# A change to a kernel

A Trainium2 kernel in raw Bass. Each change is traced through the code before it is run; then its result is given, and at the end why.

## The inputs

From the reference program:

~~~python
D_MODEL = 1024
BATCH = 1
SEQ = 256
DEPTH = 1
GRID_W = 64
CTX_LEN = 256
EPS = 1e-6
POS_BASE = 10000.0
N_MOD = 6
GLA_HEADS = 4
GLA_DK = 64
GLA_DV = 128
GLA_RANK = 16
GLA_GATE_NORM = 16.0
GLA_CHUNK = 64
GLA_QK_W = GLA_HEADS * GLA_DK
GLA_V_W = GLA_HEADS * GLA_DV
HY_WIDTH = D_MODEL - GLA_V_W
HY_ORDER = 2
HY_BANDS = 16
HY_EMB = 2 * HY_BANDS + 1
HY_HIDDEN = 64
HY_SHORT = 3
HY_MIN_DECAY = math.log(1e-2) / 1.5
HY_MAX_DECAY = math.log(1e-2) / 0.3
HY_FILTER_SCALE = 0.02
PROJ_SPLITS = (GLA_QK_W, 2 * GLA_QK_W, 2 * GLA_QK_W + GLA_V_W, 2 * GLA_QK_W + 2 * GLA_V_W,
               2 * GLA_QK_W + 2 * GLA_V_W + GLA_RANK, 2 * GLA_QK_W + 2 * GLA_V_W + 2 * GLA_RANK)
D_IN = 2 * GLA_QK_W + 2 * GLA_V_W + 2 * GLA_RANK + (HY_ORDER + 1) * HY_WIDTH
N_EXPERTS = 16
EC_FACTOR = 2
D_EXPERT = 1024
DEPTH_2 = 2
HEAD_DIM = 64
MLA_HEADS = 8
MLA_Q_RANK = 256
MLA_KV_RANK = 128
MLA_NOPE = 64
MLA_ROPE = 32
MLA_V = 64
DSA_HEADS = 4
IDX_HEADS = 8
IDX_DIM = 32
DIL_HEADS = 4
def setup_inputs(seed=0):
    out = dict(first_inputs(seed))
    for name, value in second_inputs(seed + 1).items():
        if name != "x":
            out[name + "_2"] = value
    return out
def setup_inputs(seed=0):
    import zlib
    import numpy as np
    out = dict(_drawn_inputs(seed))
    spreads = {}
    factors = {'c_ctx': 3.165,
     'norm_mix_g': 3.926,
     'gla_ba_f': 4.954,
     'gla_ba_b': 5.014,
     'gla_norm_g': 6.502,
     'hy_conv_b': 3.17,
     'hy_freq': 5.948,
     'norm_ffn_g': 4.985,
     'mla_q_norm_2': 8.0,
     'mla_kv_norm_2': 6.723,
     'router_group_b_2': 8.0,
     'router_expert_b_2': 8.0}
    for name, (base, spread) in spreads.items():
        noise = np.random.default_rng([zlib.crc32(name.encode()), seed]).standard_normal(out[name].shape)
        drawn = base * np.exp(spread * noise) if base else spread * noise
        out[name] = jnp.asarray(drawn.astype(out[name].dtype))
    for name, factor in factors.items():
        out[name] = (out[name] * factor).astype(out[name].dtype)
    return out
~~~

## The kernel

This version passes the check below. Parts that the changes do not touch are left out, as marked.

~~~python
import numpy as np
import concourse.bass as bass
from concourse import mybir
from contextlib import ExitStack
F32 = mybir.dt.float32
I32 = mybir.dt.int32
ALU = mybir.AluOpType
ACT = mybir.ActivationFunctionType
AX = mybir.AxisListType
NS = 6
N_BLOCKS = 12 + 3 + 3 + 2 + 96 + 2 * (1 + 1 + 1 + 2 + 3 + 2 + 48)
SLOT = 4096
# ... lines 13 to 17 left out
ALPHA = float((2.0 * 2) ** 0.25)
# ... lines 19 to 24 left out
P1, P1N = columns([
    ("ident", 128), ("one", 1), ("iota", 128), ("ln1g", 16), ("ln1b", 16),
    ("ln2g", 16), ("ln2b", 16), ("qn", 4), ("kvn", 2), ("inv", 3), ("rtw", 576), ("rtb", 72), ("iotn", 12),
    ("c2", 16), ("b_ada", 48), ("g_mix", 8), ("g_ffn", 8), ("g_fin", 8),
    ("g_gla", 1), ("cw0", 12), ("cw1", 12), ("cw2", 12), ("cb", 12), ("hbias", 8),
    ("hb1", 1), ("hb2", 1), ("hfreq", 1), ("w_rt", 128), ("w_ab", 256), ("wa_f", 256), ("wa_b", 256),
    ("w1", 64), ("w2", 64), ("zT", 256), ("UF", 128), ("UB", 128), ("sel2", 2),
])
P2, P2N = columns([
    ("caus", 384), ("dil", 1152), ("Rh", 128), ("Ri", 128), ("Rm", 96), ("rep96", 96), ("rep96r", 96),
    ("rep128", 128), ("rep128r", 128), ("hm", 4),
# ... lines 36 to 41 stand in the diff
    with ctx:
        A = ctx.enter_context(nc.sbuf_tensor("A", [128, 53200], F32))
        PS = ctx.enter_context(nc.psum_tensor("PS", [128, 8, 512], F32))
        names = ["pe", "dve", "act", "pool", "sp"]
        sems = {n: ctx.enter_context(nc.semaphore("s_" + n)) for n in names}
        for i in range(NS):
            sems[f"ring{i}"] = ctx.enter_context(nc.semaphore(f"s_ring{i}"))
        for n in ["in0", "in1", "in2", "in3", "in4", "out"]:
            sems[n] = ctx.enter_context(nc.semaphore("s_" + n))
        for l in range(2):
            for n in ["pe", "dve", "act", "gu", "dn"]:
# ... lines 53 to 57 left out
        def put(e, fn, *after, inc=True, sem=None, by=1):
# ... lines 59 to 63 left out
            if inc:
                count[s] += by
            queue[e].append((waits, fn, (s, by) if inc else None))
# ... lines 67 to 78 left out
        def pe(fn, *after, inc=True):
            work[0] += 0.4
            return put("pe", fn, *after, inc=inc)
        def dve(fn, *after):
            return put("dve", fn, *after)
# ... lines 84 to 90 left out
        def V(off, *dims):
            n = int(np.prod(dims))
            ap = A[:, off:off + n]
            if len(dims) == 1:
                return ap
            ls = "abcd"[:len(dims)]
            return ap.rearrange(f"p ({' '.join(ls)}) -> p {' '.join(ls)}", **dict(zip(ls, dims)))
        top = [NS * SLOT]
# ... lines 99 to 103 left out
        H = V(alloc(2048), 8, 256)
        M = V(alloc(2048), 8, 256)
# ... lines 106 to 110 left out
        ARENA = top[0]
        ARENA2 = o1 + P1["c2"][0]
        def p1(name, *dims):
            at, n = P1[name]
            return V(o1 + at, *(dims or (n,)))
        ident = p1("ident")
        ring_free = [[] for _ in range(n_blocks + NS)]
        ring_at = [0]
        def weights(key, n=SLOT):
            i = ring_at[0]
            used.append(key)
            ring_at[0] += 1
            s = i % NS
            free = ring_free[i - NS] if i >= NS else []
            assert i < NS or free, i
            t = put("sp", lambda g: g.dma_start(V(s * SLOT, SLOT)[:, 0:n], ring_d[i, :, 0:n]),
                    free, sem=f"ring{s}", by=16)
            return V(s * SLOT, SLOT), t, i
        def done_with(i, token):
            ring_free[i] = [token]
        bank_free = [[] for _ in range(8)]
        bank_at = [0]
        bank_open = set()
        def bank():
            assert len(bank_open) < 8
            while bank_at[0] % 8 in bank_open:
                bank_at[0] += 1
            b = bank_at[0] % 8
            bank_at[0] += 1
            bank_open.add(b)
            return b, PS[:, b, :], bank_free[b]
        def free(b, *tokens):
            bank_free[b] = list(tokens)
            bank_open.discard(b)
        def group(out, pairs, *after, start=True):
            for n, (l, r) in enumerate(pairs):
                last = n == len(pairs) - 1
                t = pe(lambda g, l=l, r=r, n=n, last=last: g.matmul(out, l, r, start=start and n == 0, stop=last),
                       *(after if n == 0 else ()), inc=last)
            return t
        def tr(out, in_, *after, inc=True):
            k = in_.shape[0]
            return pe(lambda g: g.transpose(out, in_, ident[0:k, 0:k]), *after, inc=inc)
        def copy(e, out, in_, *after):
            if e == "act":
                return act(lambda g: g.activation(out, in_, ACT.Copy), *after)
            return put(e, lambda g: g.tensor_copy(out, in_), *after)
        def tt(out, a, b, op, *after, e="dve"):
            return put(e, lambda g: g.tensor_tensor(out, a, b, op), *after)
        def ts(out, a, s1, s2, op0, op1, *after, e="dve"):
            if s2 is None:
                return put(e, lambda g: g.tensor_scalar(out, a, s1, None, op0), *after)
            return put(e, lambda g: g.tensor_scalar(out, a, s1, s2, op0, op1), *after)
        def stt(out, a, s, b, op0, op1, *after):
            return dve(lambda g: g.scalar_tensor_tensor(out=out, in0=a, scalar=s, in1=b, op0=op0, op1=op1), *after)
        def fn(out, in_, f, *after, scale=1.0, bias=0.0, accum=None):
            if accum is None:
                return act(lambda g: g.activation(out, in_, f, bias=bias, scale=scale), *after)
            return act(lambda g: g.activation(out, in_, f, bias=bias, scale=scale, accum_out=accum), *after)
        def recip(out, in_, *after):
            return dve(lambda g: g.reciprocal(out, in_), *after)
        def red(out, in_, op, *after, negate=False):
            return dve(lambda g: g.tensor_reduce(out=out, in_=in_, op=op, axis=AX.X, negate=negate), *after)
        def bc(ap, shape):
            return ap.to_broadcast(shape)
# ... lines 176 to 182 left out
        t_ctx = put("act", lambda g: g.dma_start(M, cT_d.rearrange("p (k t) -> p k t", k=8)), sem="in3", by=16)
# ... lines 184 to 252 left out
        b, ps, fr = bank()
# ... lines 254 to 258 left out
        b, ps, fr = bank()
# ... lines 260 to 265 left out
        for ti in range(2):
# ... lines 267 to 298 left out
        for blk in range(12):
            w, tw, i = weights(("ada", blk))
            wv = w.rearrange("p (k n) -> p k n", k=8)
# ... lines 302 to 316 left out
        b, ps = bm, psm
# ... lines 318 to 332 left out
        YS = V(oF + PF["CB"][0], 4, 512)
# ... lines 334 to 336 left out
        for blk in range(3):
            w, tw, i = weights(("hy", blk))
            wv = w.rearrange("p (k n) -> p k n", k=8)
# ... lines 340 to 351 left out
        for o in range(2):
# ... lines 353 to 373 left out
            tg = tt(YS[0:1, 0, :], Ur[0:1, 0, :], Kr[0:1, 0, :], ALU.mult, te)
            th = tt(YS[0:1, 2, :], Ui[0:1, 0, :], Ki[0:1, 0, :], ALU.mult, tf)
# ... lines 376 to 393 left out
        offs = [ARENA]
        def al(n, *dims):
            offs[0] += n
            assert offs[0] <= 53200, offs[0]
            return V(offs[0] - n, *dims)
# ... lines 399 to 425 left out
        w, tw, iqk = weights(("qk",))
        wv = w.rearrange("p (k n) -> p k n", k=8)
# ... lines 428 to 441 left out
        w, tw, iv = weights(("v",))
        wv = w.rearrange("p (k n) -> p k n", k=8)
        for s, (h, th) in enumerate(srcs):
# ... lines 445 to 451 left out
        w, tw, ig = weights(("g",))
        wv = w.rearrange("p (k n) -> p k n", k=8)
# ... lines 454 to 466 left out
        for s in (1, 0):
            h, th = srcs[s]
            is_x = s == 0
            for d in range(2):
# ... lines 471 to 482 left out
                t2 = ts(la, z, 0.0, None, ALU.min, None, t_abs, t_prev)
# ... lines 484 to 574 left out
        b, ps, fr = bank()
# ... lines 576 to 589 left out
        def project_add(key, src, t_src, scal):
            for half in range(2):
                w, tw, i = weights((*key, half))
                wv = w.rearrange("p (k n) -> p k n", k=8)
# ... lines 594 to 603 left out
        fence = now()
        offs[0] = ARENA
        XS = al(4096, 8, 512)
        HT = al(2048, 2, 1024)
        PM = al(1024, 2, 16, 32)
# ... lines 609 to 612 left out
        SIL = [al(512, 512) for _ in range(2)]
        AF = al(32, 2, 16)
        AE = al(32, 2, 16)
        AT = al(256, 256)
        SEL = al(256, 256)
        POS = al(256, 256)
        PT_ = al(32, 2, 16)
# ... lines 620 to 623 left out
        for ti in range(2):
# ... lines 625 to 631 left out
        b, ps, fr = bank()
        w_rt = p1("w_rt", 8, 16)
        for ti in range(2):
# ... lines 635 to 643 left out
        b, ps, fr = bank()
        for ti in range(2):
# ... lines 646 to 654 left out
        t_on = dve(lambda g: g.memset(AT[0:16, :], 1.0), t)
        t = dve(lambda g: g.tensor_tensor_scan(POS[0:16, :], AT[0:16, :], SEL[0:16, :], 0.0, ALU.mult, ALU.add), t_on)
        t = tt(POS[0:16, :], POS[0:16, :], SEL[0:16, :], ALU.mult, t)
        b, ps, fr = bank()
        for ti in range(2):
# ... lines 660 to 663 left out
        for ti in range(2):
            tq = tt(PM[:, ti, :, :], bc(PT_[:, ti, :].rearrange("p (e o) -> p e o", o=1), [128, 16, 32]),
# ... lines 666 to 668 left out
        for d in range(8):
            b, ps, fr = bank()
            tm = group(ps, [(HT[:, ti, d * 128:(d + 1) * 128], PM[:, ti, :, :].rearrange("p e j -> p (e j)")) for ti in range(2)], fr, tpm, t_htt)
            t_xs = copy(("act", "dve")[d % 2], XS[:, d, :], ps, tm)
# ... lines 673 to 675 left out
        t_xs = [t_xs0, t_xs]
# ... lines 677 to 685 left out
        for q in range(4):
            for half in range(2):
                gu = []
                for mat in range(2):
                    b, ps, fr = bank()
                    ws = [weights((("w_gate", "w_up")[mat], 4 * q + e, half)) for e in range(4)]
                    for k in range(8):
                        for e in range(4):
                            w, tw, i = ws[e]
                            wk = w.rearrange("p (k n) -> p k n", k=8)[:, k, :]
                            c = (4 * q + e) * 32
                            tm = pe(lambda g, ps=ps, e=e, k=k, c=c, wk=wk: g.matmul(
                                ps[32 * e:32 * e + 32, :], XS[:, k, c:c + 32], wk, start=k == 0, stop=k == 7),
                                fr, tw, t_xs, inc=k == 7 and e == 3)
# ... lines 700 to 702 left out
                S = SIL[half]
# ... lines 704 to 713 left out
            for half in range(2):
                b, ps, fr = bank()
                ws = [weights(("w_down", 4 * q + e, half)) for e in range(4)]
                for k in range(8):
                    for e in range(4):
                        w, tw, i = ws[e]
                        wk = w.rearrange("p (k n) -> p k n", k=8)[:, k, :]
                        tm = pe(lambda g, ps=ps, e=e, k=k, wk=wk: g.matmul(
                            ps[32 * e:32 * e + 32, :], HIDT[:, k, 32 * e:32 * e + 32], wk, start=k == 0, stop=k == 7),
                            fr, tw, t_h2, inc=k == 7 and e == 3)
# ... lines 724 to 738 left out
        fence = now()
        offs[0] = ARENA2
# ... lines 741 to 743 left out
        t_p2 = put("act", lambda g: g.dma_start(V(o2, P2N), p2_d), fence, sem="in4", by=16)
        TB = al(1536, 3, 2, 256)
# ... lines 746 to 749 left out
        tp = put("act", lambda g: g.dma_start(posi, bass.AP(tensor=pos_d.tensor, offset=pos_d.offset, ap=[[0, 128], [1, 256]])),
                 fence, sem="in4", by=16)
# ... lines 752 to 764 left out
        for l in range(2):
            offs[0] = arena2
            fence = now()
            CQo = offs[0]
            CQ = al(512, 2, 256)
            CKV = al(256, 1, 256)
            KPE = al(256, 256)
            KI = al(256, 256)
            BK = al(256, 256)
            QM, KM = H, M
# ... lines 775 to 795 left out
            def rotate(dst, raw, R, tab, *after):
# ... lines 797 to 802 left out
                t2 = tt(dst, raw, TB[0:k, tab, 0, :], ALU.mult, tm, t_tab, fence)
# ... lines 804 to 865 left out
            def half(e):
# ... lines 867 to 888 left out
            def mla():
                w, tw, i = weights(("A", l))
                wv = w.rearrange("p (k n) -> p k n", k=8)
# ... lines 892 to 898 left out
                t_kpe, _ = col(448, 32, KPE[0:32, :], "act")
                res["ki"], _ = col(480, 32, KI[0:32, :], "dve")
                yield
                t1, _ = col(0, 128, CQ[:, 0, :], "act")
                yield
                t2, _ = col(128, 128, CQ[:, 1, :], "dve")
# ... lines 905 to 915 left out
                w, tw, i = weights(("u", l), 2560)
# ... lines 917 to 924 left out
                t2 = tt(raw[64:96, :], ps[64:96, 0:256], TB[64:96, 2, 0, :], ALU.mult, tb, t_tab, rf)
# ... lines 926 to 938 left out
                for h in range(8):
                    t_qm, _ = yield from rotated([(wq[:, k, h, :], CQ[:, k, :]) for k in range(2)], 96, QM[0:96, h, :], p2("Rm")[0:96, :], 2,
# ... lines 941 to 951 left out
            def selected():
                w, tw, i = weights(("C", l))
                wv = w.rearrange("p (k n) -> p k n", k=8)
# ... lines 955 to 971 left out
                t2 = tt(raw, ps[:, 0:256], TB[:, 1, 0, :], ALU.mult, tb, rf, t_tab)
                free(b, t2)
                t_ki = tt(KI, raw, tmp, ALU.add, t1, t2)
                tmps["free"][n] = raws["free"][n2] = [t_ki]
                yield
                for blk, wd in ((1, 328), (0, 512)):
                    w, tw, i = weights(("V", l, blk), 8 * wd)
                    wv = w[:, 0:8 * wd].rearrange("p (k n) -> p k n", k=8)
                    for ti in range(2):
                        b, ps, fr = bank()
                        tm = group(ps[:, 0:wd], [(X[:, k, ti * 128:(ti + 1) * 128], wv[:, k, :]) for k in range(8)], fr, tw, t_x)
                        t = copy("act", VC[:, ti, blk * 512:blk * 512 + wd], ps[:, 0:wd], tm, fence)
# ... lines 984 to 987 left out
                    done_with(i, tm)
                res["vc"] = t
                n, raw, rf = take(raws)
                t = copy("dve", raw[0:64, :], BK[0:64, :], res["bk"], rf)
                t = rotate(BK[0:64, :], raw[0:64, :], p2("Rh")[0:64, 0:64], 0, t)
                raws["free"][n] = [t]
                t_bk = copy("dve", BK[64:128, :], BK[0:64, :], t)
                caus = p2("caus")
                wi = VC[:, :, 832:840]
                for ti in range(2):
# ... lines 998 to 1000 left out
                    t_a = fence
                    late = []
                    def add(h, n, rl, t, t_a):
                        if h == 0:
                            t_a = ts(acc, rl, wi[:, ti, 0:1], None, ALU.mult, None, t, res["wi"], t_a)
                        else:
                            t_a = stt(acc, rl, wi[:, ti, h:h + 1], acc, ALU.mult, ALU.add, t, t_a)
                        rls["free"][n] = [t_a]
                        return t_a
                    for h in range(8):
# ... lines 1011 to 1019 left out
                        late.append((h, n, rl, t))
                        yield
                    t_a = add(*late.pop(), t_a)
                    t = stt(acc, acc, float(32 ** -0.5 * 8 ** -0.5), caus[:, c0:c0 + nk], ALU.mult, ALU.add, t_a)
                    cur, nxt = acc, SC2[:, c0:c0 + nk]
                    for r in range(8):
                        t = dve(lambda g, cur=cur: g.max(M8, cur), t)
                        t = dve(lambda g, cur=cur, nxt=nxt: g.match_replace(out=nxt, in_to_replace=M8, in_values=cur, imm_value=LOWEST), t, fence)
                        cur = nxt
                        yield
                    t = ts(nxt, nxt, -2e38, NEG, ALU.is_gt, ALU.mult, t)
                    t_dm = tt(DM[:, c0:c0 + nk], nxt, caus[:, c0:c0 + nk], ALU.min, t, fence)
                    yield
                jobs = [(QB[half(h % 2), h // 2, :], BK[half(h % 2), :], DM, 0.125, [VC[:, ti, 768:832] for ti in range(2)],
# ... lines 1034 to 1036 left out
            def dilated():
                dil = p2("dil", 3, 384)
                tq = {}
                for blk in range(3):
                    w, tw, i = weights(("D", l, blk))
                    wv = w.rearrange("p (k n) -> p k n", k=8)
                    for j in range(4):
                        m = blk * 4 + j
                        hp, r6 = divmod(m, 6)
                        dst = (QC, KC)[r6 // 3][:, (r6 % 3) * 2 + hp, :]
                        t, tm = yield from rotated([(wv[:, k, j * 128:(j + 1) * 128], X[:, k, :]) for k in range(8)], 128, dst,
                                        p2("Rh"), 0, tw, t_x)
                        tq[m] = t
                        yield
                    done_with(i, tm)
# ... lines 1052 to 1056 left out
                def head(h):
                    hp, e = divmod(h, 2)
                    ts_ = []
                    base = (h % 2) * 3
                    def score(cfg):
                        ts_.append((yield from scores(pb3, base + cfg, st3, QC[half(e), cfg * 2 + hp, :], KC[half(e), cfg * 2 + hp, :],
                                                      dil[:, cfg, :], 0.125, [tq[6 * hp + cfg], tq[6 * hp + 3 + cfg], res["vc"]])))
                    yield from abreast([score(cfg) for cfg in range(3)], 2)
                    S = st3[:, base:base + 3, :]
                    L = lse[h % 2]
                    t = fn(L[:, 0:3, :], S[:, :, 2:4], ACT.Ln, ts_, tf.get(h - 2, []))
                    yield
                    t = tt(L[:, 0:3, :], L[:, 0:3, :], S[:, :, 0:2], ALU.subtract, t)
                    t = tt(L[:, 3, :], L[:, 0, :], L[:, 1, :], ALU.max, t)
                    t = tt(L[:, 3, :], L[:, 3, :], L[:, 2, :], ALU.max, t)
                    t = tt(L[:, 0:3, :], L[:, 0:3, :], bc(L[:, 3:4, :], [128, 3, 2]), ALU.subtract, t)
# ... lines 1073 to 1076 left out
                    t = tt(L[:, 4:7, :], S[:, :, 2:4], bc(L[:, 3:4, :], [128, 3, 2]), ALU.mult, t)
                    t = recip(L[:, 4:7, :], L[:, 4:7, :], t)
                    tf[h] = [tt(S[:, :, 4:6], L[:, 4:7, :], L[:, 0:3, :], ALU.mult, t)]
# ... lines 1080 to 1084 left out
                    def product(cfg):
                        x = yield from turned(pts[2], pb3, base + cfg, st3, tf[h])
                        hh = cfg * 4 + h
                        ob.append(pv(ps[half(e), 0:256], [VC[:, ti, hh * 64:(hh + 1) * 64] for ti in range(2)], x, cfg == 0, cfg == 2, fr))
                    yield from abreast([product(cfg) for cfg in range(3)], 2)
                    ob[1] += 1
                    if ob[1] == 2:
                        t = copy("dve", O[:, 6 + hp, :], ps[:, 0:256], ob[-1], fence)
                        free(b, t)
                        done.append(t)
                yield from abreast([head(h) for h in range(4)], 1)
            st1, st2 = stats(2), stats(2)
# ... lines 1097 to 1118 stand in the diff
            ONE4 = al(256, 256)
            LG = al(72, 2, 36)
            GH = al(8, 2, 4)
            TMP = al(64, 2, 4, 8)
            LE = al(16, 2, 8)
# ... lines 1124 to 1133 stand in the diff
                tm = group(ps[:, ti * 36:(ti + 1) * 36], [(X[:, k, ti * 128:(ti + 1) * 128], rtw[:, l, k, :]) for k in range(8)], fr, t_x)
            t = tt(LG, ps[:, 0:72].rearrange("p (t e) -> p t e", t=2), bc(p1("rtb", 2, 36)[:, l:l + 1, :], [128, 2, 36]), ALU.add, tm, fence)
            free(b, t)
            sb_ = lambda j: S8[:, j, :]
            col3 = lambda j, n: bc(S8[:, j, :].rearrange("p (t o) -> p t o", o=1), [128, 2, n])
            def one_hot_max(dst, src, n, iota, jm, jk, key, t):
                t = red(sb_(jm), src, ALU.max, t)
                t = tt(dst, src, col3(jm, n), ALU.is_equal, t)
                t = tt(dst, dst, bc(iota, [128, 2, n]), ALU.mult, t)
                t = red(sb_(jk), dst, ALU.max, t)
                return tt(dst, dst, col3(jk, n), ALU.is_equal, t)
            g4 = LG[:, :, 0:4]
            t = one_hot_max(GH, g4, 4, p1("iotn", 1, 12)[:, :, 8:12], 0, 1, None, t)
            t = tt(g4, g4, col3(0, 4), ALU.subtract, t)
            t = fn(g4, g4, ACT.Exp, t)
            t = red(sb_(2), g4, ALU.add, t)
            t_pt2 = recip(sb_(3), sb_(2), t)
            for ti in range(2):
                t = tt(TMP[:, ti, :, :], LG[:, ti, 4:36].rearrange("p (g e) -> p g e", g=4),
                       bc(GH[:, ti, :].rearrange("p (g o) -> p g o", o=1), [128, 4, 8]), ALU.mult, t_pt2)
                t = red(LE[:, ti, :], TMP[:, ti, :, :].rearrange("p g e -> p e g"), ALU.add, t)
            io8 = p1("iotn", 1, 12)[:, :, 0:8]
# ... lines 1156 to 1161 stand in the diff
            t = recip(sb_(11), sb_(10), t)
            t = tt(sb_(11), sb_(11), sb_(3), ALU.mult, t)
            t = tt(sb_(12), sb_(11), sb_(9), ALU.mult, t)
            t = tt(H1, H1, col3(11, 8), ALU.mult, t)
# ... lines 1166 to 1172 stand in the diff
                for q in range(2):
                    b, ps, fr = bank()
                    for j in range(4):
                        tm = tr(ps[:, j * 128:(j + 1) * 128], X[:, q * 4 + j, ti * 128:(ti + 1) * 128], fr, t_x, inc=j == 3)
                    t_xtt = copy("act", XTT[:, ti, q * 512:(q + 1) * 512], ps, tm, fence)
# ... lines 1178 to 1286 stand in the diff
            fence3 = now()
# ... lines 1288 to 1303 stand in the diff
            tpe = fence3
            tdv = fence3
            for e in range(32):
                tw = put("sp", lambda g, n=blk_gu[e]: g.dma_start(XW, ring_d[n, :, :]), fence3, tpe, sem="gu", by=16)
                td = put("sp", lambda g, n=blk_dn[e // 2], c=(e % 2) * 2048: g.dma_start(XD, ring_d[n, :, c:c + 2048]),
                         fence3, tpe, sem="dn", by=16)
                wv = XW.rearrange("p (k n) -> p k n", k=8)
                wd = XD.rearrange("p (f n) -> p f n", f=2)
                for ti in range(2):
                    tm = tr(PS[:, 4, ti * 128:(ti + 1) * 128], bc(GOf[:, ti, e:e + 1], [128, 128]), tg, tpe, tdv)
                tb = copy("dve", GB1, PS[:, 4, 0:256], tm)
                for mat in range(2):
                    for f in range(2):
                        tm = group(PS[:, 5 + mat, f * 256:(f + 1) * 256],
                                   [(wv[:, k, mat * 256 + f * 128:mat * 256 + f * 128 + 128], X[:, k, :]) for k in range(8)], tw, tdv)
                t = fn(XSG, PS[:, 5, :].rearrange("p (f t) -> p f t", f=2), ACT.Silu, tm, tdv)
                t = tt(XSG, XSG, PS[:, 6, :].rearrange("p (f t) -> p f t", f=2), ALU.mult, t)
                t = tt(XHD, XSG, bc(GB1.rearrange("p (o t) -> p o t", o=1), [128, 2, 256]), ALU.mult, t, tb, tpe)
                for m in range(8):
                    tm = group(PS[:, m % 4, 0:256], [(wd[:, f, m * 128:(m + 1) * 128], XHD[:, f, :]) for f in range(2)],
                               td, t, tdv)
                    tdv = tt(R[:, m, :], R[:, m, :], PS[:, m % 4, 0:256], ALU.add, tm)
                tpe = tm
            last_ = [(f"x{l}" + n, count[f"x{l}" + n]) for n in ("pe", "dve", "act")]
            for n in names:
                if n != "pool":
                    queue[n].append((dict(last_), None, None))
# ... lines 1331 to 1333 left out
            for n in ("pe", "dve", "act", "sp"):
                queue[n].append(({t_flag[0]: t_flag[1]}, (FLG[0:1, 0:1].bitcast(I32), inner[n]), None))
            t_x = layer_norm(R, X, T, p1("ln2g")[:, 8 * l:8 * l + 8], p1("ln2b")[:, 8 * l:8 * l + 8], now())
# ... lines 1337 to 1339 left out
        def play(n, eng, entries=None, seen=None):
            seen = {} if seen is None else seen
            for waits, make, inc in (main_queue[n] if entries is None else entries):
# ... lines 1343 to 1354 left out
                if inc:
                    ins.then_inc(sems[inc[0]], inc[1])
        @block.sync
        def _(eng):
# ... lines 1359 to 1361 left out
        def _(eng):
            play("pe", eng)
        @block.vector
        def _(eng):
            play("dve", eng)
        @block.scalar
        def _(eng):
            play("act", eng)
        @block.gpsimd
        def _(eng):
            play("pool", eng)
    return used
def shape_constants():
# ... lines 1375 to 1388 left out
    tt = np.linspace(0.0, 1.0, L, dtype=f32)[:, None]
# ... lines 1390 to 1411 left out
    def rot(period, at, half, n=128):
        m = np.zeros((n, n))
        for p0 in range(0, n - period + 1, period):
            for i in range(half):
                a, b = p0 + at + i, p0 + at + half + i
# ... lines 1417 to 1427 left out
    def invcol(period, at, half, rd, n=128):
        v = np.zeros(128, f32)
        for p0 in range(0, n - period + 1, period):
            v[p0 + at:p0 + at + half] = inv(rd)
# ... lines 1432 to 1451 left out
def layout(i, order):
    K = shape_constants()
    F = np.float32
    n = {k: np.asarray(v) for k, v in i.items()}
    def part(w, c, width=512):
# ... lines 1457 to 1497 left out
    one = np.ones((1, 1), F)
# ... lines 1499 to 1502 left out
    p1 = pack(P1, P1N, dict(
# ... lines 1504 to 1512 left out
        iota=np.broadcast_to(np.arange(1, 129, dtype=F), (128, 128)),
# ... lines 1514 to 1545 left out
~~~

## The check

Each version is built for the chip and then run in the instruction-level simulator with its race detector on. The run must end, and the outputs must be finite and agree with the reference within bounds. A version can fail by a data race, a semaphore race, a deadlock, NaN or inf, wrong values, a read of memory that it has not written, or a refusal by the build. The simulator fills memory that was never written with NaN and refuses most reads of bytes that still belong to an earlier tile. The race detector takes semaphore waits and drains, with what follows from them, as order. Queue order serves between TensorE's matmuls and transposes, except in the row-tile case below; on another engine it does not order a compute instruction's write after an earlier compute instruction's read, whatever the distance. It also counts as data races, when nothing orders them, two engines on one PSUM bank and 32-partition quadrant, reads included; two matmuls from different row tiles of one tiling mode into one bank and quadrant; and two Pool instructions in which different Q7 cores both read or both write the same 16 partitions, the cores being counted from each operand's start partition. A wait on an engine's compute instruction covers its earlier compute instructions. Most reads of SBUF or PSUM bytes last written under another tensor's name are refused, padding included.

## Change 1, to the kernel above

~~~diff
--- before.py
+++ after.py
@@ -36,6 +36,7 @@
 ])
 PF, PFN = columns([("CF", 1024), ("IC", 1024), ("CB", 1024), ("decay", 1024), ("w3", 2048), ("mF", 128), ("mB", 128)])
 CAP = 128
+CAPX = 64
 def program(nc, ring_d, n_blocks, p1_d, p2_d, pf_d, xT_d, cT_d, pos_d, out_d):
     used = []
     ctx = ExitStack()
@@ -1097,22 +1098,31 @@
             pb3, st3 = buffers(6, 384), stats(6)
             lse = [al(16, 8, 2) for _ in range(2)]
             res = {}
-            print("arena", offs[0])
             merge([(mla(), 60), (selected(), 42), (dilated(), 88)])
             t = project_add(("o", l), O, done, lambda m, ps, t: stt(X[:, m, :], X[:, m, :], ALPHA, ps, ALU.mult, ALU.add, t))
             t_x = layer_norm(X, X, T, p1("ln1g")[:, 8 * l:8 * l + 8], p1("ln1b")[:, 8 * l:8 * l + 8], t)
             fence = now()
             offs[0] = arena2
             XTT = H.rearrange("p (a b) c -> p a (b c)", a=2)
+            XGT = V(NS * SLOT + 4096, 4, 1024)
             PGo = offs[0]
             PG = al(1024, 2, 4, 128)
             PGT = al(1024, 4, 256)
-            XG = al(4096, 8, 512)
-            YGo = offs[0]
-            YG = al(4096, 4, 1024)
-            GS = al(32, 4, 8)
-            PSG = al(8, 2, 4)
-            GOV = al(8, 2, 4)
+            XSo = offs[0]
+            XS2 = [al(2048, 8, 256) for _ in range(2)]
+            YEo = offs[0]
+            YE2 = [al(1024, 1024) for _ in range(2)]
+            PX2 = [al(512, 8, 64) for _ in range(2)]
+            PXG = [al(512, 8, 64) for _ in range(2)]
+            QT = [al(128, 128) for _ in range(2)]
+            GO = al(64, 2, 4, 8)
+            GB1 = al(256, 256)
+            PSX = al(72, 2, 36)
+            SEL2 = al(72, 2, 36)
+            POSG = al(128, 2, 4, 16)
+            GX = al(64, 4, 16)
+            GOV = al(64, 2, 4, 8)
+            GOG = al(8, 2, 4)
             FLG = al(1, 1)
             GR = al(256, 256)
             GR2 = al(256, 256)
@@ -1124,10 +1134,11 @@
             L2_ = al(16, 2, 8)
             H1 = al(16, 2, 8)
             H2 = al(16, 2, 8)
+            HS = al(16, 2, 8)
             S8 = al(32, 16, 2)
-            GT = al(64, 2, 4, 8)
             SG = [al(256, 256) for _ in range(2)]
             HD = [al(256, 2, 128) for _ in range(2)]
+            print("arena", offs[0])
             b, ps, fr = bank()
             rtw = p1("rtw", 2, 8, 36)
             for ti in range(2):
@@ -1156,6 +1167,13 @@
             t = one_hot_max(H1, LE, 8, io8, 4, 5, None, t)
             t = stt(L2_, H1, NEG, LE, ALU.mult, ALU.add, t)
             t = one_hot_max(H2, L2_, 8, io8, 6, 7, None, t)
+            t = tt(HS, H1, H2, ALU.add, t)
+            t_sel = [copy("act", SEL2[:, :, 0:4], GH, t, fence)]
+            for ti in range(2):
+                t = tt(SEL2[:, ti, 4:36].rearrange("p (g e) -> p g e", g=4),
+                       bc(GH[:, ti, :].rearrange("p (g o) -> p g o", o=1), [128, 4, 8]),
+                       bc(HS[:, ti, :].rearrange("p (o e) -> p o e", o=1), [128, 4, 8]), ALU.mult, t)
+            t_sel.append(t)
             t = tt(sb_(8), sb_(6), sb_(4), ALU.subtract, t)
             t = fn(sb_(9), sb_(8), ACT.Exp, t)
             t = ts(sb_(10), sb_(9), 1.0, None, ALU.add, None, t)
@@ -1166,7 +1184,7 @@
             t = tt(H2, H2, col3(12, 8), ALU.mult, t)
             t = tt(H1, H1, H2, ALU.add, t)
             for ti in range(2):
-                t = tt(GT[:, ti, :, :], bc(GH[:, ti, :].rearrange("p (g o) -> p g o", o=1), [128, 4, 8]),
+                t = tt(POSG[:, ti, :, 8:16], bc(GH[:, ti, :].rearrange("p (g o) -> p g o", o=1), [128, 4, 8]),
                        bc(H1[:, ti, :].rearrange("p (o e) -> p o e", o=1), [128, 4, 8]), ALU.mult, t)
             t_gt = t
             for ti in range(2):
@@ -1178,109 +1196,181 @@
                     free(b, t_xtt)
             b, ps, fr = bank()
             for ti in range(2):
-                tm = tr(ps[0:4, ti * 128:(ti + 1) * 128], GH[:, ti, :], fr, t_gt)
-            t = copy("dve", GR[0:4, :], ps[0:4, 0:256], tm)
+                tm = tr(ps[0:36, ti * 128:(ti + 1) * 128], SEL2[:, ti, :], fr, t_sel)
+            t = copy("act", GR[0:36, :], ps[0:36, 0:256], tm, fence)
             free(b, t)
-            t_on = dve(lambda g: g.memset(ONE4[0:4, :], 1.0), fence)
-            t = dve(lambda g: g.tensor_tensor_scan(GR2[0:4, :], ONE4[0:4, :], GR[0:4, :], 0.0, ALU.mult, ALU.add), t, t_on)
-            t_pos = tt(GR2[0:4, :], GR2[0:4, :], GR[0:4, :], ALU.mult, t)
+            t_on = dve(lambda g: g.memset(ONE4[0:36, :], 1.0), fence)
+            t = dve(lambda g: g.tensor_tensor_scan(GR2[0:36, :], ONE4[0:36, :], GR[0:36, :], 0.0, ALU.mult, ALU.add), t, t_on)
+            t_pos = tt(GR2[0:36, :], GR2[0:36, :], GR[0:36, :], ALU.mult, t)
             b, ps, fr = bank()
             for ti in range(2):
-                tm = tr(ps[:, ti * 4:(ti + 1) * 4], GR2[0:4, ti * 128:(ti + 1) * 128], fr, t_pos)
-            t_psg = copy("dve", PSG, ps[:, 0:8].rearrange("p (t g) -> p t g", t=2), tm)
-            free(b, t_psg)
+                tm = tr(ps[:, ti * 36:(ti + 1) * 36], GR2[0:36, ti * 128:(ti + 1) * 128], fr, t_pos)
+            t_psx = copy("dve", PSX, ps[:, 0:72].rearrange("p (t g) -> p t g", t=2), tm)
+            free(b, t_psx)
             for ti in range(2):
-                t_pg = tt(PG[:, ti, :, :], bc(PSG[:, ti, :].rearrange("p (g o) -> p g o", o=1), [128, 4, 128]),
-                          bc(p1("iota", 1, 128), [128, 4, 128]), ALU.is_equal, t_psg, fence)
-            t_ov = ts(GOV, PSG, float(CAP) + 0.5, None, ALU.is_gt, None, t_psg)
-            t = red(S8[:, 13, 0:1], GOV.rearrange("p t g -> p (t g)"), ALU.add, t_ov)
+                t_pg = tt(PG[:, ti, :, :], bc(PSX[:, ti, 0:4].rearrange("p (g o) -> p g o", o=1), [128, 4, 128]),
+                          bc(p1("iota", 1, 128), [128, 4, 128]), ALU.is_equal, t_psx, fence)
+            t_posg = [
+                copy("act", POSG[:, ti, :, 0:8], PSX[:, ti, 4:36].rearrange("p (g e) -> p g e", g=4), t_psx) for ti in range(2)]
             b, ps, fr = bank()
-            tm = group(ps[0:1, 0:1], [(S8[:, 13, 0:1], p1("one"))], fr, t)
-            t_flag = copy("dve", FLG[0:1, :].bitcast(I32), ps[0:1, 0:1], tm)
-            free(b, t_flag)
-            b, ps, fr = bank()
-            for g4_ in range(4):
-                tm = group(ps[:, g4_ * 8:(g4_ + 1) * 8], [(PG[:, ti, g4_, :], H1[:, ti, :]) for ti in range(2)], fr, t_pg, t_gt)
-            t_gs = copy("dve", GS, ps[:, 0:32].rearrange("p (g e) -> p g e", g=4), tm)
-            free(b, t_gs)
-            for d in range(8):
-                b, ps, fr = bank()
-                tm = group(ps, [(XTT[:, ti, d * 128:(d + 1) * 128], PG[:, ti, :, :].rearrange("p g s -> p (g s)")) for ti in range(2)],
-                           fr, t_pg, t_xtt)
-                t = copy(("act", "dve")[d % 2], XG[:, d, :], ps, tm)
-                free(b, t)
-                if d == 6:
-                    t_xg0 = t
-            t_xg = [t_xg0, t]
-            for g4_ in range(4):
-                b, ps, fr = bank()
-                for ti in range(2):
-                    tm = tr(ps[:, ti * 128:(ti + 1) * 128], PG[:, ti, g4_, :], fr, t_pg, inc=ti == 1)
-                t_pgt = copy("act", PGT[:, g4_, :], ps[:, 0:256], tm)
-                free(b, t_pgt)
-            acc_after = [bank_free[x] for x in range(4)]
+            for g_ in range(4):
+                tm = group(ps[:, g_ * 16:(g_ + 1) * 16], [(PG[:, ti, g_, :], POSG[:, ti, g_, :]) for ti in range(2)],
+                           fr, t_pg, t_gt, t_posg)
+            t_gx = copy("dve", GX, ps[:, 0:64].rearrange("p (g e) -> p g e", g=4), tm)
+            free(b, t_gx)
             gbank = [4]
             def high_bank():
                 bb = gbank[0]
                 gbank[0] = 4 + (bb - 3) % 4
                 return bb, PS[:, bb, :], bank_free[bb]
-            t_sg = [[], []]
-            t_hd = [[], []]
+            acc_after = [bank_free[x] for x in range(4)]
+            t_xgt = {}
+            t_px = {}
+            t_xs = {}
+            r_px = [[], [], [], []]
+            r_xs = [[], []]
+            r_sg, r_hd, r_qt, r_ye = [[], []], [[], []], [[], []], [[], []]
+            th, tt_, ty = {}, {}, {}
             held = {}
-            def gate_up(e):
-                g_, x_ = divmod(e, 8)
-                w, tw, i = weights(("gu", l, e))
-                wv = w.rearrange("p (k n) -> p k n", k=8)
+            def group_gather(g_, half):
                 b, ps, fr = high_bank()
-                tm = group(ps, [(XG[:, k, g_ * 128:(g_ + 1) * 128], wv[:, k, :]) for k in range(8)], fr, tw, t_xg)
-                done_with(i, tm)
-                S = SG[e % 2]
-                t = fn(S, ps[:, 0:256], ACT.Silu, tm, t_sg[e % 2])
-                t = stt(S, S, GS[:, g_, x_:x_ + 1], ps[:, 256:512], ALU.mult, ALU.mult, t, t_gs)
+                tm = group(ps, [(PG[:, ti, g_, :], XTT[:, ti, half * 512:(half + 1) * 512]) for ti in range(2)], fr, t_pg, t_xtt)
+                t = copy(("act", "dve")[half], XGT[:, g_, half * 512:(half + 1) * 512], ps, tm, fence)
                 free(b, t)
-                return t
-            def turn(e, t):
+                t_xgt.setdefault(g_, []).append(t)
+            def places(g_):
+                x = g_ % 2
+                t = tt(PX2[x], bc(GX[:, g_, 0:8].rearrange("p (e o) -> p e o", o=1), [128, 8, 64]),
+                       bc(p1("iota", 1, 128)[:, :, 0:64], [128, 8, 64]), ALU.is_equal, t_gx, r_px[x], fence)
+                t2 = tt(PXG[x], PX2[x], bc(GX[:, g_, 8:16].rearrange("p (e o) -> p e o", o=1), [128, 8, 64]),
+                        ALU.mult, t, r_px[2 + x])
+                t_px[g_] = [t, t2]
+            def expert_gather(u, part):
+                g_, hf = divmod(u, 2)
+                px = PX2[g_ % 2].rearrange("p e c -> p (e c)")[:, hf * 256:(hf + 1) * 256]
+                for dd in range(2):
+                    d0 = part * 4 + dd * 2
+                    b, ps, fr = high_bank()
+                    for d in (d0, d0 + 1):
+                        tm = group(ps[:, (d - d0) * 256:(d - d0 + 1) * 256], [(XGT[:, g_, d * 128:(d + 1) * 128], px)],
+                                   fr, t_xgt[g_], t_px[g_])
+                    t = copy(("act", "dve")[dd], XS2[u % 2][:, d0:d0 + 2, :], ps.rearrange("p (d c) -> p d c", d=2), tm,
+                             r_xs[u % 2], fence)
+                    free(b, t)
+                    t_xs.setdefault(u, []).append(t)
+                r_px[g_ % 2] = [tm]
+            def gate_up(p):
+                u = p // 2
+                ws = [weights(("gu", l, 2 * p + s)) for s in range(2)]
+                b, ps, fr = high_bank()
+                for k in range(8):
+                    for s in range(2):
+                        w, tw, i = ws[s]
+                        wk = w.rearrange("p (k n) -> p k n", k=8)[:, k, :]
+                        c = ((p % 2) * 2 + s) * 64
+                        tm = pe(lambda g, ps=ps, s=s, k=k, c=c, wk=wk, u=u: g.matmul(
+                            ps[64 * s:64 * s + 64, :], XS2[u % 2][:, k, c:c + 64], wk, start=k == 0, stop=k == 7),
+                            fr, tw, t_xs[u], inc=k == 7 and s == 1)
+                for w, tw, i in ws:
+                    done_with(i, tm)
+                r_xs[u % 2] = [tm]
+                S = SG[p % 2]
+                t = fn(S, ps[:, 0:256], ACT.Silu, tm, r_sg[p % 2], fence)
+                t = tt(S, S, ps[:, 256:512], ALU.mult, t)
+                free(b, t)
+                th[p] = t
+            def turn(p):
                 b, ps, fr = high_bank()
                 for f in range(2):
-                    tm = tr(ps[:, f * 128:(f + 1) * 128], SG[e % 2][:, f * 128:(f + 1) * 128], fr, t, inc=f == 1)
-                t_sg[e % 2] = [tm]
-                t = copy("act", HD[e % 2], ps[:, 0:256].rearrange("p (f s) -> p f s", f=2), tm, t_hd[e % 2])
-                free(b, t)
-                return t
-            def down(e, t):
-                g_, x_ = divmod(e, 8)
-                if e % 2 == 0:
-                    held["dn"] = weights(("dn", l, e))
-                w, tw, i = held["dn"]
-                wd = w.rearrange("p (e f n) -> p e f n", e=2, f=2)[:, e % 2, :, :]
+                    tm = tr(ps[:, f * 128:(f + 1) * 128], SG[p % 2][:, f * 128:(f + 1) * 128], fr, th[p], inc=f == 1)
+                r_sg[p % 2] = [tm]
+                x = (p // 4) % 2
+                pxg = PXG[x].rearrange("p e c -> p (e c)")[:, (p % 4) * 128:(p % 4 + 1) * 128]
+                tq = tr(ps[:, 256:384], pxg, t_px[p // 4])
+                r_px[2 + x] = [tq]
+                t = copy("act", HD[p % 2], ps[:, 0:256].rearrange("p (f s) -> p f s", f=2), tq, r_hd[p % 2], fence)
+                t2 = copy("act", QT[p % 2], ps[:, 256:384], tq, r_qt[p % 2], fence)
+                free(b, t, t2)
+                tt_[p] = (t, t2)
+            def down(p):
+                w, tw, i = weights(("dn", l, 2 * p))
+                wd = w.rearrange("p (e f n) -> p e f n", e=2, f=2)
+                ty[p] = []
+                for half in range(2):
+                    b, ps, fr = high_bank()
+                    for f in range(2):
+                        for s in range(2):
+                            tm = pe(lambda g, ps=ps, s=s, f=f, half=half, wd=wd, p=p: g.matmul(
+                                ps[64 * s:64 * s + 64, :], HD[p % 2][:, f, 64 * s:64 * s + 64],
+                                wd[:, s, f, half * 512:(half + 1) * 512], start=f == 0, stop=f == 1),
+                                fr, tw, tt_[p][0], inc=s == 1 and f == 1)
+                    t = copy(("act", "dve")[half], YE2[p % 2][:, half * 512:(half + 1) * 512], ps, tm, r_ye[p % 2], fence)
+                    free(b, t)
+                    ty[p].append(t)
+                done_with(i, tm)
+                r_hd[p % 2] = [tm]
+            def group_sum(p):
+                g_, x = divmod(p, 4)
                 for half in range(2):
                     bb = 2 * (g_ % 2) + half
-                    for f in range(2):
-                        tm = pe(lambda g, bb=bb, f=f, half=half, wd=wd, e=e, x_=x_: g.matmul(
-                            PS[:, bb, :], HD[e % 2][:, f, :], wd[:, f, half * 512:(half + 1) * 512],
-                            start=x_ == 0 and f == 0, stop=x_ == 7 and f == 1), tw, t, acc_after[bb], inc=half == 1 and f == 1)
-                t_hd[e % 2] = [tm]
-                if e % 2:
-                    done_with(i, tm)
-                if x_ == 7:
+                    tm = pe(lambda g, bb=bb, half=half, p=p, x=x: g.matmul(
+                        PS[:, bb, :], QT[p % 2], YE2[p % 2][:, half * 512:(half + 1) * 512], start=x == 0, stop=x == 3),
+                        ty[p], tt_[p][1], acc_after[bb], inc=half == 1)
+                r_qt[p % 2] = [tm]
+                r_ye[p % 2] = [tm]
+                if x == 3:
+                    held["yg"] = []
                     for half in range(2):
                         bb = 2 * (g_ % 2) + half
-                        tcp = copy("dve", YG[:, g_, half * 512:(half + 1) * 512], PS[:, bb, :], tm)
+                        tcp = copy(("act", "dve")[half], XGT[:, g_, half * 512:(half + 1) * 512], PS[:, bb, :], tm, r_px[g_ % 2])
                         acc_after[bb] = [tcp]
                         bank_free[bb] = [tcp]
-                    held["yg"] = tcp
-            th, tturn = {}, {}
-            for e in range(34):
-                if e < 32:
-                    th[e] = gate_up(e)
-                if 0 <= e - 2:
-                    down(e - 2, tturn[e - 2])
-                if 0 <= e - 1 < 32:
-                    tturn[e - 1] = turn(e - 1, th[e - 1])
-            R = M
+                        held["yg"].append(tcp)
+            group_gather(0, 0)
+            group_gather(0, 1)
+            places(0)
+            expert_gather(0, 0)
+            expert_gather(0, 1)
+            t_pgt = []
+            for p in range(16 + 3):
+                if p < 16:
+                    gate_up(p)
+                    if p % 4 < 2 and p < 12:
+                        group_gather(p // 4 + 1, p % 4)
+                        if p % 4 == 1:
+                            places(p // 4 + 1)
+                    if p < 14:
+                        expert_gather(p // 2 + 1, p % 2)
+                if 0 <= p - 3:
+                    group_sum(p - 3)
+                if 0 <= p - 2 < 16:
+                    down(p - 2)
+                if 0 <= p - 1 < 16:
+                    turn(p - 1)
+                if p % 4 == 3 and p < 16:
+                    g_ = p // 4
+                    b, ps, fr = high_bank()
+                    for ti in range(2):
+                        tm = tr(ps[:, ti * 128:(ti + 1) * 128], PG[:, ti, g_, :], fr, t_pg, inc=ti == 1)
+                    t = copy("act", PGT[:, g_, :], ps[:, 0:256], tm, fence)
+                    free(b, t)
+                    t_pgt.append(t)
+                if p == 1:
+                    for ti in range(2):
+                        t = ts(GOV[:, ti, :, :], PSX[:, ti, 4:36].rearrange("p (g e) -> p g e", g=4), float(CAPX) + 0.5, None,
+                               ALU.is_gt, None, t_psx, fence)
+                        t = ts(GOG[:, ti, :], PSX[:, ti, 0:4], float(CAP) + 0.5, None, ALU.is_gt, None, t)
+                        t_ov = tt(GOV[:, ti, :, :], GOV[:, ti, :, :],
+                                  bc(GOG[:, ti, :].rearrange("p (g o) -> p g o", o=1), [128, 4, 8]), ALU.max, t)
+                    t = red(S8[:, 13, 0:1], GOV.rearrange("p t g e -> p (t g e)"), ALU.add, t_ov)
+                    b, ps, fr = high_bank()
+                    tm = group(ps[0:1, 0:1], [(S8[:, 13, 0:1], p1("one"))], fr, t)
+                    t_flag = copy("dve", FLG[0:1, :].bitcast(I32), ps[0:1, 0:1], tm)
+                    free(b, t_flag)
+            R = H
             for d in range(8):
                 b, ps, fr = high_bank()
-                tm = group(ps[:, 0:256], [(YG[:, g_, d * 128:(d + 1) * 128], PGT[:, g_, :]) for g_ in range(4)], fr, held["yg"], t_pgt)
+                tm = group(ps[:, 0:256], [(XGT[:, g_, d * 128:(d + 1) * 128], PGT[:, g_, :]) for g_ in range(4)], fr, held["yg"], t_pgt)
                 t = stt(R[:, d, :], X[:, d, :], ALPHA, ps[:, 0:256], ALU.mult, ALU.add, tm)
                 free(b, t)
             bank_at[0] = 0
@@ -1288,16 +1378,13 @@
             inner = {n: [] for n in names}
             prefix[0] = f"x{l}"
             queue.update(inner)
-            XW = XG.rearrange("p a b -> p (a b)")
-            XD = V(YGo, 2048)
-            GO = V(YGo + 2048, 2, 4, 8)
-            GB1 = V(YGo + 2112, 256)
+            XW = V(XSo, SLOT)
+            XD = V(YEo, 2048)
             XSG = V(PGo, 2, 256)
             XHD = V(PGo + 512, 2, 256)
             t = None
             for ti in range(2):
-                tg = tt(GO[:, ti, :, :], GT[:, ti, :, :], bc(GOV[:, ti, :].rearrange("p (g o) -> p g o", o=1), [128, 4, 8]),
-                        ALU.mult, fence3)
+                tg = tt(GO[:, ti, :, :], POSG[:, ti, :, 8:16], GOV[:, ti, :, :], ALU.mult, fence3)
             GOf = GO.rearrange("p t g e -> p t (g e)")
             blk_gu = [used.index(("gu", l, e)) for e in range(32)]
             blk_dn = [used.index(("dn", l, e)) for e in range(0, 32, 2)]
~~~

### Trace

1. Hunks in order.
 - `CAPX = 64` is a new constant.
 - The `print` moves.
 - The arena drops XG, YG, GS, PSG, the old GOV and GT. It adds XS2, YE2, PX2, PXG, QT, GO, GB1, PSX, SEL2, POSG, GX, GOV, GOG and HS. XGT is laid at `NS * SLOT + 4096`.
 - The router adds HS and SEL2, and gates go to `POSG[..., 8:16]`.
 - The scan runs on 36 rows, and GX is made from PG and POSG.
 - The expert loop becomes 16 pairs with `group_gather`, `places`, `expert_gather`, `gate_up`, `turn`, `down` and `group_sum`, on banks 4-7 and accumulators 0-3.
 - PGT transposes and the flag move into the loop, and R becomes H.
 - The overflow path takes XW, XD, GO and GB1 from new places.

2. Space. Removed: 4096+4096+32+8+8+64 = 8304 floats. Added: 4096+2048+1024+1024+256+64+256+72+72+128+64+64+8+16 = 9192. Growth is 888 floats, 3552 bytes. The value of `arena2` and some allocations are in omitted lines, so the total cannot be formed. The attention arena starts at the same `arena2` and its size is not printed in full either. This stays a residual risk.

3. Where is XGT? It covers 4096 floats from `NS * SLOT + 4096`. `top = [NS * SLOT]`, then five omitted lines, then H and M of 2048 each. If one 2048 buffer precedes H, H is 2048-4096, M is 4096-6144, and XGT covers M and the next 2048. ARENA2 is `o1 + P1["c2"][0]`, which suggests o1 is the last allocation, so the constants probably do not lie in that window. The omitted lines decide it. XTT is H, and it must survive while XGT is written; under this layout it does. The first XGT writes carry `fence`, taken after the layer norm, so former readers are finished.

4. Router. `HS = H1 + H2` runs before H1 is scaled, on a chained DVE token. The ACT copy into `SEL2[:, :, 0:4]` waits `t, fence`; the DVE writes touch 4:36 only. `t_sel` holds both tokens and the transpose takes both. The output is 36 partitions by 256 columns in one bank, legal. GR is written on ACT with `fence`, ONE4 on DVE with `fence`, and the scan waits for both. The transpose back uses `ident[0:36, 0:36]` and fills 72 columns. PSX reads exactly those.

5. GX. POSG 8:16 comes from DVE (`t_gt`), 0:8 from ACT (`t_posg`), and the matmul waits for `t_pg, t_gt, t_posg`. Four groups each complete before the next `start` in the bank, so a cleared bit hurts nothing, as the Trainium skill's PSUM page describes for `first_mm`. Each slot gets one token's positions and gates; empty slots get 0 and match no iota value 1..64.

6. Banks. From 4, `4 + (bb - 3) % 4` gives 5, 6, 7, 4. Every use frees its bank before the next `high_bank()` call. Do the accumulators collide with these? They are `2 * (g_ % 2) + half`, banks 0-3, and start from `bank_free` after the last `bank()` call. Group 2 returns to banks 0 and 1 and waits `acc_after` from group 0's copies.

7. Loop, first trips. Before p=0: XGT group 0, places(0), and unit 0 into XS2[0]. p=0: gate_up(0) reads XS2[0] columns 0:128; group_gather(1,0); unit 1 part 0 into XS2[1]. p=1: gate_up(1), group_gather(1,1), places(1), unit 1 part 1, turn(0), flag. p=2: gate_up(2) has u=1, with all four copies recorded; unit 2 needs `t_xgt[1]` and `t_px[1]`, both set at p≤1. It overwrites XS2[0], last read by gate_up(1), and waits `r_xs[0]`.

8. Middle, p=5: places(2) writes PX2[0] and PXG[0]. PX2[0] was read by expert_gather units 0 and 1 on PE, covered by `r_px[0]`. It was also read by DVE in the PXG product, and DVE order alone would not cover that. expert_gather waits `t_px[g_]`, which is `[t, t2]`, so its PE token carries t2. PXG[0] was read by turn(0..3), the last at p=4, and `r_px[2]` is that token.

9. Two-deep buffers at trip p. group_sum(p-3) reads QT and YE2 of parity p-3. turn(p-1) then overwrites QT of the same parity with `r_qt` just set. down(p-2) writes YE2 of parity p, whose last reader group_sum(p-4) ran one trip before. HD of parity p-1 was read by down(p-3). SG of parity p was read by turn(p-2) at trip p-1, in `r_sg`, and that turn waited for the DVE product. All are waited.

10. Do 64-row outputs at `64 * s` break the bank rules? Both stationary operands have 128 contraction rows, so these are column tiles of one row tile. The skill's tensor and PSUM pages put bits per quadrant, and s=0 and s=1 occupy disjoint quadrant pairs. Interleaved starts do not clear each other. `group_sum` starts at x=0 and stops at x=3 in its own bank.

11. XGT reuse. At x=3, p=4g+6, the sum copies overwrite XGT[:, g_]. Its readers, units 2g and 2g+1, finished issuing by p=4g+1, before `tm` on PE. The copies wait `tm`, and a wait on a PE instruction covers earlier ones. The final reads wait `held["yg"]`, one ACT and one DVE token of group 3, which cover groups 0-2 on those engines. `t_pgt` lists all four transposes, made at p=3, 7, 11 and 15.

12. Math. XS2 is tokens by expert slot, SG is (s,slot) by 256, and HD is its transpose. YE2 is (s,slot) by 1024. QT is PXG transposed, (s,slot) by group slot, with gates inside. The product gives the gated sum per group slot. Columns `(p % 4) * 128` name experts 2p and 2p+1, matching the weights.

13. Last trips. p=13 gathers unit 7, p=15 runs gate_up(15), p=18 runs group_sum(15). The ring takes 32 gu and 16 dn blocks per layer, 48 as in N_BLOCKS. Each block is released in the same call that takes it, so `assert i < NS or free` holds and no cycle of waits appears. The old `held["dn"]` goes with its user.

14. Overflow. GOV is position over 64, maxed with group position over 128; GO multiplies by gates. A token dropped by either cap contributes zero in the fast path and its full gate in the slow one. GOG is read after a chained token. XW covers both XS2 and XD both YE2, 4096 and 2048 floats, after `fence3`. GO and GB1 no longer lie behind XD.

15. R=H. H held XTT, whose last readers are PE matmuls at p≤9; the `stt` waits a later PE `tm`. `layer_norm(R, X, ...)` follows `now()`.

16. Weighing. No fault was found in ordering, banks or arithmetic. Unclosed are the arena total and the XGT base, both in omitted lines. The riskiest new access is the XGT overwrite by group sums, closed by `PS[:, bb, :], tm, r_px[g_ % 2]`. The forecast is a pass.

Verdict before the run: it passes the check (chance of passing: 84 in 100).

### Result

The version passed the check.

## Why change 1 passed

A near version failed with a data race:

~~~text
PsumBankConflict: PSUM bank conflict (core 0): Activation READ(PS) and the earlier PE WRITE(PS) both use PSUM bank 6, partitions 0-31, and nothing orders them: the earlier instruction is PE instruction #2354 and engine Activation is only synchronized with PE instructions through #2353.
Prior Instruction I-3328 :  PE Matmult out=[dt.float32@PS_set+3328:[[4096, 128], [1, 128]]] in=[dt.float32@A_set+32992:[[53200, 128], [1, 128]], dt.float32@A_set+47074:[[53200, 128], [1, 128]]] start_tensor_calc=True stop_tensor_calc=True is_transpose=True tile_size=(128, 128) tile_position=(0, 0)  update:S[s_pe]++1
[cut]
~~~

From that version to this one:

~~~diff
--- before.py
+++ after.py
@@ -1289,6 +1289,6 @@
                 tq = tr(ps[:, 256:384], pxg, t_px[p // 4])
                 r_px[2 + x] = [tq]
-                t = copy("act", HD[p % 2], ps[:, 0:256].rearrange("p (f s) -> p f s", f=2), tm, r_hd[p % 2], fence)
-                t2 = copy("dve", QT[p % 2], ps[:, 256:384], tq, r_qt[p % 2], fence)
+                t = copy("act", HD[p % 2], ps[:, 0:256].rearrange("p (f s) -> p f s", f=2), tq, r_hd[p % 2], fence)
+                t2 = copy("act", QT[p % 2], ps[:, 256:384], tq, r_qt[p % 2], fence)
                 free(b, t, t2)
                 tt_[p] = (t, t2)
@@ -1342,10 +1342,10 @@
                     if p < 14:
                         expert_gather(p // 2 + 1, p % 2)
+                if 0 <= p - 3:
+                    group_sum(p - 3)
                 if 0 <= p - 2 < 16:
                     down(p - 2)
                 if 0 <= p - 1 < 16:
                     turn(p - 1)
-                if 0 <= p - 3:
-                    group_sum(p - 3)
                 if p % 4 == 3 and p < 16:
                     g_ = p // 4
~~~

The easiest place to break is `turn(p)`. One bank receives three transposes: two of `SG` into columns 0:256 (last token `tm`) and one of `pxg` into columns 256:384 (token `tq`). The near version's `HD` copy on Activation waited only for `tm`, so it could read the bank while the third transpose wrote it. The message fits exactly: offset 3328 is 6 × 512 + 256, so the write is `ps[:, 256:384]` in bank 6, PE instruction #2354, while Activation was synchronized through #2353. Disjoint columns do not help. By the task's check and the PSUM page, order is needed per bank and 32-partition quadrant.

Here both copies wait `tq`, and both run on `"act"`. The near version had `QT` on `"dve"`, and with no order between the two copies, two engines reading one bank would also be counted.

The second differing place is the call order. `turn(p-1)` and `group_sum(p-3)` share `QT` parity. At p=3, `turn(2)` writes `QT[0]`, which `group_sum(0)` must read first; with `group_sum` ahead, the read is issued and `r_qt` holds its token. In the near order the overwrite came first. No message shows that second fault; it follows from the code and was not run separately.

On a chip. No chip run of this version is shown, and a pass in the simulator leaves that open.

The trace in hindsight. Step 9 decided the `QT` half correctly: `group_sum(p-3)` reads before `turn(p-1)` overwrites, with `r_qt` just set. The other half was missed. Step 6 says banks are freed before the next `high_bank()` call but never examines the third transpose in `turn`, nor that both copies wait `tq` on one engine, so the risk the near version failed on was not closed. Step 12 is false in "XS2 is tokens by expert slot": `XGT[:, g_, d * 128:(d + 1) * 128]` is the stationary operand, so `XS2` is model features by expert slot. Steps 2 and 3 rested on left-out lines; the pass settles that the arena fits and that the placement of `XGT` does no harm under the check.

To carry over. When one PSUM bank collects several transposes that are copied out in parts, check that every copy waits for the last PE write into the bank and that copies on different engines are ordered. When a two-deep software pipeline is reordered, check that each buffer's reader is issued before the call that overwrites its parity.
